# A change to a kernel

A Trainium2 kernel in Tile. Each change is traced through the code before it is run; then its result is given, and at the end why.

## The inputs

From the reference program:

~~~python
D_MODEL = 1024
BATCH = 1
SEQ = 1024
DEPTH = 2
GRID_W = 64
N_HEADS = 16
N_KV_HEADS = 4
HEAD_DIM = D_MODEL // N_HEADS
GROUP = N_HEADS // N_KV_HEADS
Q_BLOCK = 128
ROPE_THETA = 10000.0
ATTN_QKV = N_HEADS * HEAD_DIM + 2 * N_KV_HEADS * HEAD_DIM
GLA_HEADS = 4
GLA_DK = D_MODEL // 2 // GLA_HEADS
GLA_DV = D_MODEL // GLA_HEADS
GLA_QK = GLA_HEADS * GLA_DK
GLA_V = GLA_HEADS * GLA_DV
GATE_RANK = 16
GATE_TAU = 16.0
GLA_CHUNK = 64
GLA_IN = 2 * GLA_QK + 2 * GLA_V + 2 * GATE_RANK
D_FF = 4 * D_MODEL
N_MIXERS = 2
N_ATTN = (DEPTH + 1) // 2
N_GLA = DEPTH // 2
EPS = 1e-6
kernel_name = 'hybrid_gqa_axialrope_bigla_sqrelu'
_drawn_inputs = setup_inputs
def setup_inputs(seed: int = 0) -> dict:
    key = jax.random.key(seed)
    ks = jax.random.split(key, 16)
    nrm = lambda k, shape, fan_in: jax.random.normal(k, shape, jnp.float32) * (fan_in ** -0.5)
    gain = lambda k, shape: 1.0 + 0.05 * jax.random.normal(k, shape, jnp.float32)
    return {
        'x': jax.random.normal(ks[0], (BATCH, SEQ, D_MODEL), jnp.float32),
        'norm_mix': gain(ks[1], (DEPTH, D_MODEL)),
        'norm_mlp': gain(ks[2], (DEPTH, D_MODEL)),
        'attn_w_qkv': nrm(ks[3], (N_ATTN, D_MODEL, ATTN_QKV), D_MODEL),
        'attn_q_norm': gain(ks[4], (N_ATTN, HEAD_DIM)),
        'attn_k_norm': gain(ks[5], (N_ATTN, HEAD_DIM)),
        'attn_w_o': nrm(ks[6], (N_ATTN, N_HEADS * HEAD_DIM, D_MODEL), N_HEADS * HEAD_DIM),
        'gla_w_in': nrm(ks[7], (N_GLA, D_MODEL, GLA_IN), D_MODEL),
        'gla_w_gate_up': nrm(ks[8], (N_GLA, 2, GATE_RANK, GLA_QK), GATE_RANK),
        'gla_b_gate': 0.1 * jax.random.normal(ks[9], (N_GLA, 2, GLA_QK), jnp.float32),
        'gla_out_norm': gain(ks[10], (N_GLA, GLA_DV)),
        'gla_w_o': nrm(ks[11], (N_GLA, GLA_V, D_MODEL), GLA_V),
        'mlp_w_in': nrm(ks[12], (DEPTH, D_MODEL, D_FF), D_MODEL),
        'mlp_w_out': nrm(ks[13], (DEPTH, D_FF, D_MODEL), D_FF),
        'final_norm': gain(ks[14], (D_MODEL,)),
    }
def setup_inputs(seed=0):
    import zlib
    import numpy as np
    out = dict(_drawn_inputs(seed))
    spreads = {}
    factors = {'attn_q_norm': 8.0, 'attn_k_norm': 8.0, 'gla_b_gate': 3.001, 'gla_out_norm': 2.938}
    for name, (base, spread) in spreads.items():
        noise = np.random.default_rng([zlib.crc32(name.encode()), seed]).standard_normal(out[name].shape)
        drawn = base * np.exp(spread * noise) if base else spread * noise
        out[name] = __import__('jax').numpy.asarray(drawn.astype(out[name].dtype))
    for name, factor in factors.items():
        out[name] = (out[name] * factor).astype(out[name].dtype)
    return out
~~~

## The kernel

This version passes the check below.

~~~python
from contextlib import ExitStack
from functools import partial
import concourse.bass as bass
import concourse.tile as tile
from concourse import mybir
from concourse.masks import make_identity
F32 = mybir.dt.float32
F32R = mybir.dt.float32r
AF = mybir.ActivationFunctionType
ALU = mybir.AluOpType
AX = mybir.AxisListType
PSUM = bass.MemoryType.PSUM
DRAM = bass.MemoryType.DRAM
P = 128
D = 1024
S = 1024
KT = D // P
HN = S // 2
HALF = (slice(0, HN), slice(HN, S))
EPS = 1e-6
FF = 4096
NFT = FF // P
FG = 2
NCH = S // P
TW = 132
LEAD = 22
LAG = 3
C_MIX0, C_MLP0, C_MIX1, C_MLP1, C_FIN, C_QA, C_QB, C_KA, C_KB, C_OUT, NCOL = 0, 8, 16, 24, 32, 40, 41, 42, 43, 44, 46
def trunk_kernel(tc, xT, wqk, wv, wo, win0, wout0, gqk, gv, gr, gz, gate, gwo, win1, wout1, cols, rope, cmat, yT):
    nc = tc.nc
    def pool_of(stack, name, bufs=1, side=None):
        return stack.enter_context(tc.tile_pool(name=name, bufs=bufs, side=side, reuse_waits="tile"))
    with ExitStack() as top:
        const = pool_of(top, "const")
        wraw = pool_of(top, "wraw", 2)
        wpool = pool_of(top, "wpool", 3)
        big = pool_of(top, "big", 16)
        tmp = pool_of(top, "tmp")
        psum = top.enter_context(tc.tile_pool(name="psum", bufs=1, space=PSUM))
        dram = top.enter_context(tc.tile_pool(name="dram", bufs=1, space=DRAM))
        nc.scalar.preload_act_table_set("natural_log_exp_and_others")
        colt = const.tile([P, NCOL], F32, name="colt")
        nc.sync.dma_start(out=colt, in_=cols)
        gneg = const.tile([P, NCOL], F32, name="gneg")
        nc.vector.tensor_scalar_mul(gneg, colt, -0.5)
        ident = const.tile([P, P], F32, name="ident")
        make_identity(nc, ident)
        ones_f = const.tile([P, P], F32, name="ones_f")
        nc.vector.memset(ones_f, 1.0)
        ones = const.tile([P, P], F32R, name="ones")
        nc.scalar.copy(out=ones, in_=ones_f)
        epst = const.tile([P, 1], F32, name="epst")
        nc.vector.memset(epst, EPS)
        PS_BUFS = {"a": 4, "b": 2, "c": 2}
        def bank(tag):
            return psum.tile([P, HN], F32, tag=tag, name="ps_" + tag, bufs=PS_BUFS[tag])
        def split(hi, lo, src, leng=None):
            nc.scalar.copy(out=hi, in_=src)
            (leng or nc.vector).tensor_tensor(out=lo, in0=src, in1=hi.bitcast(F32), op=ALU.subtract)
        def load_w(src, pool=None, tag="w"):
            raw = wraw.tile([P, D], F32, tag="raw", name="raw")
            nc.sync.dma_start(out=raw, in_=src)
            pl = pool or wpool
            wh = pl.tile([P, D], F32R, tag=tag + "h", name=tag + "h")
            wl = pl.tile([P, D], F32R, tag=tag + "l", name=tag + "l")
            split(wh, wl, raw)
            return wh, wl
        def mm3(ps, wh, wl, xh, xl, start, stop):
            nc.tensor.matmul(ps, wh, xh, start=start, stop=False)
            nc.tensor.matmul(ps, wh, xl, start=False, stop=False)
            nc.tensor.matmul(ps, wl, xh, start=False, stop=stop)
        def proj(tag, w, x, half):
            ps = bank(tag)
            for k in range(KT):
                ks = slice(k * P, k * P + P)
                mm3(ps, w[0][:, ks], w[1][:, ks], x[0][k][half], x[1][k][half], k == 0, k == KT - 1)
            return ps
        def halves(n):
            return [[None, None] for _ in range(n)]
        def newton(x, eps, out=None):
            r0 = tmp.tile([P, HN], F32, tag="rs_r", name="rs_r")
            nc.scalar.activation(out=r0, in_=x, func=AF.Ln, bias=epst)
            nc.scalar.activation(out=r0, in_=r0, func=AF.Exp, scale=-0.5)
            t = tmp.tile([P, HN], F32, tag="rs_t", name="rs_t")
            nc.vector.tensor_tensor(out=t, in0=r0, in1=r0, op=ALU.mult)
            nc.vector.scalar_tensor_tensor(out=t, in0=x, scalar=eps, in1=t, op0=ALU.add, op1=ALU.mult)
            out = t if out is None else out
            nc.vector.scalar_tensor_tensor(out=out, in0=t, scalar=-3.0, in1=r0, op0=ALU.add, op1=ALU.mult)
            return out
        class SumSquares:
            def __init__(self, eng):
                self.eng, self.acc = eng, None
            def add(self, part):
                sq = tmp.tile([P, HN], F32, tag="sq", name="sq", bufs=2)
                nc.scalar.activation(out=sq, in_=part, func=AF.Square)
                if self.acc is not None:
                    self.eng.tensor_tensor(out=sq, in0=self.acc, in1=sq, op=ALU.add)
                self.acc = sq
            def parts(self):
                ah = tmp.tile([P, HN], F32R, tag="sqh", name="sqh")
                al = tmp.tile([P, HN], F32R, tag="sql", name="sql")
                split(ah, al, self.acc)
                self.acc = ah, al
            def total(self, mat):
                if not isinstance(self.acc, tuple):
                    self.parts()
                ps = bank("c")
                nc.tensor.matmul(ps, mat, self.acc[0], start=True, stop=False)
                nc.tensor.matmul(ps, mat, self.acc[1], start=False, stop=True)
                return ps
            def rms(self, n, out=None):
                x = tmp.tile([P, HN], F32, tag="rs_x", name="rs_x")
                nc.scalar.activation(out=x, in_=self.total(ones), func=AF.Copy, scale=1.0 / n)
                return newton(x, EPS, out)
        def gain_split(h, g, xh, xl, k, half, sums):
            xh[k][half] = big.tile([P, HN], F32R, tag="hi", name="xh")
            xl[k][half] = big.tile([P, HN], F32R, tag="lo", name="xl")
            gk = colt[:, g + k : g + k + 1]
            nc.scalar.activation(out=xh[k][half], in_=h, func=AF.Copy, scale=gk)
            sums.add(h)
            nc.vector.scalar_tensor_tensor(out=xl[k][half], in0=h, scalar=gk, in1=xh[k][half].bitcast(F32), op0=ALU.mult, op1=ALU.subtract)
        def by_token(r, half, rt):
            ps = bank("c")
            for i in range(4):
                nc.tensor.transpose(ps[:, i * P : i * P + P], r[:, i * P : i * P + P], ident)
            nc.scalar.activation(out=rt[:, half * 4 : half * 4 + 4], in_=ps.rearrange("p (a b) -> p a b", b=P)[:, :, 0], func=AF.Copy, scale=-0.5)
        kv_dram = dram.tile([4, P, S], F32, name="kv_dram")
        q_dram = [dram.tile([4, P, S], F32, name=f"q_dram{t}") for t in range(4)]
        with ExitStack() as at:
            right = at.enter_context(ExitStack())
            ph0 = at.enter_context(ExitStack())
            pool = pool_of(ph0, "ph0")
            xh, xl, xr = halves(KT), halves(KT), halves(KT)
            rx = pool.tile([P, 2, HN], F32, name="rx")
            rx2 = pool.tile([P, 2, HN], F32, name="rx2")
            rt = const.tile([P, NCH], F32, name="rt")
            xstack = at.enter_context(ExitStack())
            xpool = pool_of(xstack, "xpool", 16)
            wk = [load_w(wqk[8])]
            for half in range(2):
                for k in range(KT):
                    xr[k][half] = xpool.tile([P, HN], F32, tag="xr", name="xr")
                    nc.sync.dma_start(out=xr[k][half], in_=xT[k][:, HALF[half]])
                if half == 0:
                    wk.append(load_w(wqk[9]))
            for half in range(2):
                sums = SumSquares(nc.vector)
                for k in range(KT):
                    gain_split(xr[k][half], C_MIX0, xh, xl, k, half, sums)
                sums.rms(D, rx[:, half])
                nc.scalar.activation(out=rx2[:, half], in_=rx[:, half], func=AF.Square, scale=0.0625)
                by_token(rx[:, half], half, rt)
            x = (xh, xl)
            xstack.close()
            apool = pool_of(right, "apool", side="right")
            va = apool.tile([P, NCH, 2, 3, 64], F32R, name="va")
            vb = apool.tile([P, NCH, 2, 3, 64], F32R, name="vb")
            kp = pool_of(right, "kp", 2, side="right")
            qps = [pool_of(right, "qp", 1, side="right")]
            sp = pool_of(right, "sp", 2, side="right")
            kst, q1, q2, mx = {}, {}, {}, {}
            def load_k(g):
                a = kp.tile([P, S], F32R, tag="k1", name="k1")
                b = kp.tile([65, S], F32R, tag="k2", name="k2")
                rows = slice(g * 32, g * 32 + 32)
                for i in range(4):
                    nc.sync.dma_start(out=a[i * 32 : i * 32 + 32].bitcast(F32), in_=kv_dram[i, rows])
                for i in range(2):
                    nc.sync.dma_start(out=b[i * 32 : i * 32 + 32].bitcast(F32), in_=kv_dram[i, rows])
                nc.scalar.activation(out=b[64:65], in_=a[64:65].bitcast(F32), func=AF.Copy, scale=0.0, bias=1.0)
                kst[g] = (a, b)
            def load_q(h):
                qp = qps[min(h % 3, 1)]
                a = qp.tile([P, S], F32R, tag="q1", name="q1")
                b = qp.tile([65, S], F32R, tag="q2", name="q2")
                src, rows = q_dram[h // 4], slice((h % 4) * 32, (h % 4) * 32 + 32)
                for i in range(4):
                    nc.sync.dma_start(out=a[i * 32 : i * 32 + 32].bitcast(F32), in_=src[i % 2, rows])
                for i in range(2):
                    nc.sync.dma_start(out=b[i * 32 : i * 32 + 32].bitcast(F32), in_=src[2 + i, rows])
                q1[h], q2[h] = a, b
                mx[h] = sp.tile([P, 16], F32, tag="mx", name="mx")
            def max_step(h, i):
                c, half = i // 2, i % 2
                ps = bank("b")
                nc.tensor.matmul(ps, q1[h][:, c * P : c * P + P], kst[h // 4][0][:, HALF[half]], start=True, stop=True)
                nc.vector.tensor_reduce(out=mx[h][:, half * 8 + c : half * 8 + c + 1], in_=ps, axis=AX.X, op=ALU.max, negate=True)
            def max_end(h):
                m = mx[h]
                nc.vector.tensor_tensor(out=m[:, :8], in0=m[:, :8], in1=m[:, 8:], op=ALU.min)
                pt = bank("b")
                nc.tensor.transpose(pt[:8, :P], m[:, :8], ident)
                row = sp.tile([8, P], F32R, tag="row", name="row")
                nc.scalar.copy(out=row, in_=pt[:8, :P])
                nc.sync.dma_start(out=q2[h][64:65].rearrange("p (a b) -> p a b", a=8).bitcast(F32), in_=row.bitcast(F32))
            tabs = pool.tile([P, 2, S], F32, name="tabs")
            blk = pool.tile([P, P], F32R, name="blk")
            nc.sync.dma_start(out=tabs, in_=rope[:, : 2 * S].rearrange("p (a b) -> p a b", a=2))
            blk_f = pool.tile([P, HN], F32, tag="t2", name="blk_f")[:, :P]
            nc.sync.dma_start(out=blk_f, in_=rope[:, 2 * S :])
            nc.scalar.copy(out=blk, in_=blk_f)
            def qk_tile(t, w=None):
                w = w or [load_w(wqk[2 * t]), load_w(wqk[2 * t + 1])]
                ga, gb = (C_KA, C_KB) if t == 4 else (C_QA, C_QB)
                for half in range(2):
                    pab = [proj("a", w[i], x, half) for i in range(2)]
                    rope_end()
                    sums = SumSquares(nc.vector)
                    for ps in pab:
                        sums.add(ps)
                    ab = []
                    for ps, g, nm in ((pab[0], ga, "qa"), (pab[1], gb, "qb")):
                        u = pool.tile([P, HN], F32, tag=nm, name=nm)
                        nc.scalar.activation(out=u, in_=ps, func=AF.Copy, scale=colt[:, g : g + 1])
                        ab.append(u)
                    sums.parts()
                    rope_late.append(partial(rotate, t, half, sums, *ab))
            rope_late = []
            def rope_end():
                if rope_late:
                    rope_late.pop()()
            def rotate(t, half, sums, a, b):
                sl = HALF[half]
                xq = tmp.tile([P, HN], F32, tag="rs_x", name="rs_x")
                nc.vector.tensor_tensor(out=xq, in0=sums.total(blk), in1=rx2[:, half], op=ALU.mult)
                r = newton(xq, EPS)
                nc.vector.tensor_tensor(out=r, in0=r, in1=rx[:, half], op=ALU.mult)
                cc, ss = tabs[:, 0, sl], tabs[:, 1, sl]
                for i, (u, v, op) in enumerate(((a, b, ALU.subtract), (b, a, ALU.add))):
                    t1 = pool.tile([P, HN], F32, tag="t1", name="t1", bufs=2)
                    t2 = pool.tile([P, HN], F32, tag="t2", name="t2")
                    (nc.gpsimd if i else nc.vector).tensor_tensor(out=t1, in0=u, in1=cc, op=ALU.mult)
                    nc.gpsimd.tensor_tensor(out=t2, in0=v, in1=ss, op=ALU.mult)
                    nc.vector.tensor_tensor(out=t1, in0=t1, in1=t2, op=op)
                    nc.vector.scalar_tensor_tensor(out=t1, in0=t1, scalar=(0.25 if t == 4 else 0.03125), in1=r, op0=ALU.mult, op1=ALU.mult)
                    hi = pool.tile([P, HN], F32R, tag=f"qo{i}", name="qoh")
                    lo = pool.tile([P, HN], F32R, tag=f"qo{2 + i}", name="qol")
                    split(hi, lo, t1)
                    dst = kv_dram if t == 4 else q_dram[t]
                    nc.sync.dma_start(out=dst[i, :, sl], in_=hi.bitcast(F32))
                    nc.sync.dma_start(out=dst[2 + i, :, sl], in_=lo.bitcast(F32))
            def v_tiles():
                wvv = [load_w(wv[i]) for i in range(2)]
                for c in range(NCH):
                    if c == 2:
                        rope_end()
                        ph0.close()
                    ps = bank("a")
                    half, cs = c // 4, slice((c % 4) * P, (c % 4) * P + P)
                    for k in range(KT):
                        ns = slice((k % 4) * 256, (k % 4) * 256 + 256)
                        mm3(ps[:, :256], xh[k][half][:, cs], xl[k][half][:, cs], wvv[k // 4][0][:, ns], wvv[k // 4][1][:, ns], k == 0, k == KT - 1)
                    pv = ps[:, :256].rearrange("p (a b d) -> p a b d", a=2, b=2)
                    for i in range(2):
                        nc.scalar.activation(out=va[:, c, i, ::2], in_=pv[:, i], func=AF.Copy, scale=rt[:, c : c + 1])
                        nc.vector.scalar_tensor_tensor(out=vb[:, c, i, ::2], in0=pv[:, i], scalar=rt[:, c : c + 1], in1=va[:, c, i, ::2].bitcast(F32), op0=ALU.mult, op1=ALU.subtract)
            qk_tile(4, wk)
            qk_tile(0)
            fill = ones_f[:, None, :64].to_broadcast([P, NCH * 2, 64])
            nc.gpsimd.tensor_copy(out=va[:, :, :, 1].rearrange("p c a d -> p (c a) d"), in_=fill)
            nc.gpsimd.tensor_scalar_mul(vb[:, :, :, 1].rearrange("p c a d -> p (c a) d"), fill, 0.0)
            qk_tile(1)
            qk_tile(2)
            qk_tile(3)
            load_k(0)
            load_q(0)
            for i in range(16):
                max_step(0, i)
            max_end(0)
            v_tiles()
            oh, ol = halves(KT), halves(KT)
            pp = pool_of(at, "pp", 4)
            qps.append(pool_of(at, "qp2", 2))
            queue = []
            def scores(h, half, c):
                g, cs, sl = h // 4, slice(c * P, c * P + P), HALF[half]
                ps = bank("a")
                nc.tensor.matmul(ps, kst[g][0][:, cs], q1[h][:, sl], start=True, stop=False)
                nc.tensor.matmul(ps, kst[g][1][:, cs], q2[h][:, sl], start=False, stop=True)
                p = pp.tile([P, HN], F32, tag="p", name="p", bufs=3)
                phh = pp.tile([P, HN], F32R, tag="ph", name="ph")
                pll = pp.tile([P, HN], F32R, tag="pl", name="pl")
                nc.scalar.activation(out=phh, in_=ps, func=AF.Exp)
                nc.scalar.activation(out=p, in_=ps, func=AF.Exp)
                (nc.vector if c % 2 == 0 else nc.gpsimd).tensor_tensor(out=pll, in0=p, in1=phh.bitcast(F32), op=ALU.subtract)
                queue.append((h, half, c, phh, pll))
            def values():
                h, half, c, phh, pll = queue.pop(0)
                g = h // 4
                if c == 0:
                    out_bank[0] = bank("c")
                po = out_bank[0]
                two = slice(g % 2, g % 2 + 2)
                mm3(po, va[:, c, g // 2, two].rearrange("p a d -> p (a d)"), vb[:, c, g // 2, two].rearrange("p a d -> p (a d)"),
                    phh, pll, c == 0, c == NCH - 1)
                if c < NCH - 1:
                    return
                if h % 2 == 0:
                    oh[h // 2][half] = big.tile([P, HN], F32R, tag="hi", name="oh")
                    ol[h // 2][half] = big.tile([P, HN], F32R, tag="lo", name="ol")
                dst_h, dst_l = oh[h // 2][half], ol[h // 2][half]
                r0 = tmp.tile([P, HN], F32, tag="rs_r", name="r0")
                tt = tmp.tile([P, HN], F32, tag="rs_t", name="tt")
                top_, bot = slice(0, 64), slice(64, P)
                orow, srow = (bot, top_) if g % 2 else (top_, bot)
                nc.scalar.activation(out=r0[srow], in_=po[srow], func=AF.Ln)
                nc.scalar.activation(out=r0[srow], in_=r0[srow], func=AF.Exp, scale=-1.0)
                nc.vector.tensor_tensor(out=tt[srow], in0=po[srow], in1=r0[srow], op=ALU.mult)
                nc.vector.scalar_tensor_tensor(out=tt[orow], in0=tt[srow], scalar=-2.0, in1=r0[srow], op0=ALU.add, op1=ALU.mult)
                nc.vector.scalar_tensor_tensor(out=r0[orow], in0=po[orow], scalar=-1.0, in1=tt[orow], op0=ALU.mult, op1=ALU.mult)
                rows = bot if h % 2 else top_
                nc.scalar.copy(out=dst_h[rows], in_=r0[orow])
                src = r0
                if rows != orow:
                    nc.scalar.copy(out=tt[rows], in_=r0[orow])
                    src = tt
                nc.vector.tensor_tensor(out=dst_l[rows], in0=src[rows], in1=dst_h[rows].bitcast(F32), op=ALU.subtract)
            out_bank = [None]
            unit = 16
            for step in range(256):
                h = step // 16
                scores(h, step // 8 % 2, step % 8)
                while unit < min(256, step + LEAD):
                    n, i = unit // 16, unit % 16
                    if i == 0:
                        if n % 4 == 0:
                            load_k(n // 4)
                        load_q(n)
                    max_step(n, i)
                    if i == 15:
                        max_end(n)
                    unit += 1
                if len(queue) > LAG:
                    values()
            while queue:
                values()
            right.close()
        h_dram = dram.tile([KT, P, S], F32, name="h_dram")
        def layer_rest(w, src, o, gcol, win, wout, last):
            with ExitStack() as ph:
                nn = pool_of(ph, "nn")
                hp = pool_of(ph, "hp")
                pool = pool_of(ph, "mlpp", 3)
                ht = halves(KT)
                x = halves(KT), halves(KT)
                rm = [None, None]
                def mid_norm(half, sums):
                    rm[half] = sums.rms(D, wpool.tile([P, HN], F32, tag="ro", name="rm", bufs=2))
                late = None
                for half in range(2):
                    sums = SumSquares(nc.vector if half else nc.gpsimd)
                    for m in range(KT):
                        if late and m == 4:
                            mid_norm(*late)
                        wm = load_w(w[m])
                        xr = nn.tile([P, HN], F32, tag="xn", name="xr", bufs=2)
                        nc.sync.dma_start(out=xr, in_=src[m][:, HALF[half]])
                        ps = proj("a", wm, o, half)
                        h = ht[m][half] = hp.tile([P, HN], F32, name=f"h{m}_{half}")
                        nc.vector.tensor_tensor(out=h, in0=ps, in1=xr, op=ALU.add)
                        gain_split(h, gcol, *x, m, half, sums)
                    late = half, sums
                w1, hid = {}, {}
                def hidden(f, half):
                    if half == 0:
                        w1[f] = load_w(win[f])
                        hid[f] = [pool.tile([P, S], F32R, tag=t, name=t) for t in ("hh", "hl")]
                    sl = HALF[half]
                    ps = proj("a", w1[f], x, half)
                    r = nn.tile([P, HN], F32, tag="xn", name="r", bufs=2)
                    nc.vector.scalar_tensor_tensor(out=r, in0=ps, scalar=0.0, in1=rm[half], op0=ALU.max, op1=ALU.mult)
                    sq = nn.tile([P, HN], F32, tag="r2", name="r2", bufs=2)
                    nc.scalar.activation(out=sq, in_=r, func=AF.Square, scale=0.5)
                    split(hid[f][0][:, sl], hid[f][1][:, sl], sq)
                todo = [(0, 0), (1, 0), (2, 0), (0, 1), (1, 1), (2, 1)] + [(f, half) for f in range(3, NFT) for half in range(2)]
                for f0 in range(0, NFT, FG):
                    while todo and todo[0][0] < f0 + FG or (f0 + FG - 1, 1) in todo:
                        if late and todo[0] == (0, 1):
                            mid_norm(*late)
                            late = None
                        hidden(*todo.pop(0))
                    ws = [load_w(wout[f], pool, "v") for f in range(f0, f0 + FG)]
                    final = f0 + FG == NFT
                    if final:
                        xo, ro = (halves(KT), halves(KT)), [None, None]
                    for half in range(2):
                        sl = HALF[half]
                        sums = SumSquares(nc.vector if last else nc.gpsimd)
                        for m in range(KT):
                            if final and half and m == 5 and not last:
                                norm_of(0, late)
                            ms = slice(m * P, m * P + P)
                            ps = bank("a" if final and m % 3 < 2 else "b")
                            for i in range(FG):
                                mm3(ps, ws[i][0][:, ms], ws[i][1][:, ms], hid[f0 + i][0][:, sl], hid[f0 + i][1][:, sl], i == 0, i == FG - 1)
                            h = ht[m][half]
                            nc.vector.tensor_tensor(out=h, in0=ps, in1=h, op=ALU.add)
                            if final and last:
                                sums.add(h)
                            elif final:
                                gain_split(h, C_MIX1, *xo, m, half, sums)
                                nc.sync.dma_start(out=h_dram[m][:, sl], in_=h)
                        early, late = late, sums
                        def norm_of(half, sums):
                            ro[half] = sums.rms(D, wpool.tile([P, HN], F32, tag="ro", name="ro", bufs=2))
                if last:
                    norm_of(0, early)
                    norm_of(1, late)
                    for half in range(2):
                        for k in range(KT):
                            h = ht[k][half]
                            nc.scalar.activation(out=h, in_=h, func=AF.Copy, scale=gneg[:, C_FIN + k : C_FIN + k + 1])
                            (nc.gpsimd if k % 3 == 2 else nc.vector).tensor_tensor(out=h, in0=h, in1=ro[half], op=ALU.mult)
                            nc.sync.dma_start(out=yT[k][:, HALF[half]], in_=h)
                return xo, ro, partial(norm_of, 1, late)
        x, rg, norm_end = layer_rest(wo, xT, (oh, ol), C_MLP0, win0, wout0, False)
        og_dram = dram.tile([2, KT, P, S], F32, name="og_dram")
        with ExitStack() as ph:
            xh, xl = x
            g1 = pool_of(ph, "g1")
            gc = pool_of(ph, "gc")
            g2 = pool_of(ph, "g2", 2)
            cm = gc.tile([P, 2 * TW + 2 * P], F32, name="cm")
            nc.sync.dma_start(out=cm, in_=cmat)
            tmat = cm[:, : 2 * TW].rearrange("p (d n) -> p d n", d=2)
            mask = cm[:, 2 * TW : 2 * TW + P].bitcast(mybir.dt.uint32)
            diag = cm[:, 2 * TW + P :]
            zt = gc.tile([33, S], F32, name="zt")
            rt = gc.tile([P, NCH], F32, name="rt")
            nc.vector.memset(zt[32:33], 1.0)
            def log_sigmoid(ps, out=None):
                e = g2.tile([P, HN], F32, tag="ls_e", name="ls_e")
                nc.scalar.activation(out=e, in_=ps, func=AF.Abs)
                nc.scalar.activation(out=e, in_=e, func=AF.Exp, scale=-1.0)
                nc.scalar.activation(out=e, in_=e, func=AF.Ln, bias=1.0)
                o = e if out is None else out
                nc.vector.scalar_tensor_tensor(out=o, in0=ps, scalar=0.0, in1=e, op0=ALU.min, op1=ALU.subtract)
                return o
            def in_proj(hd, wz=None, late=None):
                gt = g2.tile([33, 256], F32, tag="gt", name="gt", bufs=1)
                nc.sync.dma_start(out=gt, in_=gate[:, hd])
                kt = g2.tile([P, S], F32, tag="kt", name="kt")
                qt = g2.tile([P, S], F32, tag="qt", name="qt", bufs=1)
                wk = load_w(gqk[2 * hd + 1])
                wq = load_w(gqk[2 * hd]) if wz else None
                def feat(t, w, half, scale, n=P):
                    nc.vector.scalar_tensor_tensor(
                        out=t[:n, HALF[half]], in0=proj("b", w, x, half)[:n], scalar=-0.5 * scale, in1=rg[half][:n],
                        op0=ALU.mult, op1=ALU.mult)
                for half in range(2):
                    if wz:
                        if half:
                            norm_end()
                        feat(zt, wz, half, 1.0, 32)
                        feat(qt, wq, half, P ** -0.5)
                    feat(kt, wk, half, 1.0)
                    if half == 0 and late:
                        late()
                if wz:
                    for half in range(2):
                        by_token(rg[half], half, rt)
                lg = g1.tile([P, NCH, 256], F32, tag="lg", name="lg")
                def logits(c):
                    ps = bank("b")
                    for i in range(2):
                        nc.tensor.matmul(ps[:, i * 256 : i * 256 + 256], zt[:, (c + i) * P : (c + i + 1) * P], gt, start=True, stop=True)
                    log_sigmoid(ps, lg[:, c : c + 2].rearrange("p a b -> p (a b)"))
                wvv = [load_w(gv[2 * hd + i]) for i in range(2)]
                v = g2.tile([P, NCH, 256], F32, tag="v", name="v")
                for c in range(NCH - 1, -1, -1):
                    half, cs = c // 4, slice((c % 4) * P, (c % 4) * P + P)
                    if c % 2:
                        logits(c - 1)
                    ps = bank("b")
                    for k in range(KT):
                        ns = slice((k % 4) * 256, (k % 4) * 256 + 256)
                        mm3(ps[:, :256], xh[k][half][:, cs], xl[k][half][:, cs], wvv[k // 4][0][:, ns], wvv[k // 4][1][:, ns], k == 0, k == KT - 1)
                    nc.scalar.activation(out=v[:, c], in_=ps[:, :256], func=AF.Copy, scale=rt[:, c : c + 1])
                if not wz:
                    wq = load_w(gqk[2 * hd])
                    for half in range(2):
                        feat(qt, wq, half, P ** -0.5)
                return qt, kt, lg, v
            def silu_r(hd):
                sr = []
                for e in range(2):
                    w = load_w(gr[2 * hd + e])
                    t = g1.tile([P, S], F32, tag=f"sr{e}", name=f"sr{e}")
                    for half in range(2):
                        ps = proj("b", w, x, half)
                        y = t[:, HALF[half]]
                        nc.vector.scalar_tensor_tensor(out=y, in0=ps, scalar=-0.5, in1=rg[half], op0=ALU.mult, op1=ALU.mult)
                        ls = log_sigmoid(y)
                        nc.scalar.activation(out=ls, in_=ls, func=AF.Exp)
                        nc.vector.tensor_tensor(out=y, in0=y, in1=ls, op=ALU.mult)
                    sr.append(t)
                return sr
            def sweep_back(qt, kt, lg, v):
                qe = g1.tile([P, NCH, 2, P], F32, tag="qe", name="qe")
                am = g1.tile([P, NCH, P], F32, tag="am", name="am")
                sb_ = g1.tile([P, NCH, 256], F32, tag="sb", name="sb")
                kf = g1.tile([P, NCH, P], F32, tag="kf", name="kf")
                ex = g1.tile([P, NCH, 2, 4], F32, tag="ex", name="ex")
                st = None
                for c in range(NCH - 1, -1, -1):
                    cs = slice(c * P, c * P + P)
                    pb = bank("a")
                    for d in range(2):
                        nc.tensor.matmul(pb[:, d * TW : d * TW + TW], lg[:, c, d * P : d * P + P], tmat[:, d], start=True, stop=True)
                    b = pb[:, : 2 * TW].rearrange("p (d n) -> p d n", d=2)
                    nc.scalar.activation(out=ex[:, c], in_=b[:, :, P:], func=AF.Exp)
                    e1 = g2.tile([P, 2, P], F32, tag="e1", name="e1")
                    e2 = g2.tile([P, 2, P], F32, tag="e2", name="e2")
                    nc.scalar.activation(out=e2, in_=b[:, :, :P], func=AF.Exp, scale=-1.0)
                    nc.scalar.activation(out=e1, in_=b[:, :, :P], func=AF.Exp)
                    ke = g2.tile([P, 2, P], F32, tag="ke", name="ke")
                    nc.vector.tensor_tensor(out=ke, in0=e2, in1=kt[:, None, cs].to_broadcast([P, 2, P]), op=ALU.mult)
                    nc.vector.tensor_tensor(out=qe[:, c], in0=e1, in1=qt[:, None, cs].to_broadcast([P, 2, P]), op=ALU.mult)
                    pa = bank("a")
                    for d in range(2):
                        nc.tensor.transpose(pa[:, 256 + d * P : 384 + d * P], ke[:, d], ident)
                    for d in range(2):
                        nc.tensor.matmul(pa[:, d * P : d * P + P], ke[:, d], qe[:, c, d], start=True, stop=True)
                    kn = g2.tile([P, P], F32, tag="kn", name="kn")
                    nc.scalar.copy(out=kn, in_=pa[:, 384:])
                    if c < NCH - 1:
                        nc.scalar.copy(out=kf[:, c], in_=pa[:, 256:384])
                    nc.scalar.copy(out=am[:, c], in_=pa[:, :P])
                    nc.vector.copy_predicated(am[:, c], mask, pa[:, P : 2 * P])
                    nc.gpsimd.tensor_tensor(out=am[:, c], in0=am[:, c], in1=diag, op=ALU.mult)
                    if c < NCH - 1:
                        nc.vector.tensor_scalar(out=sb_[:, c], in0=st, scalar1=ex[:, c, 1, 0:1], scalar2=None, op0=ALU.mult)
                    if c > 0:
                        pk = bank("a")
                        nc.tensor.matmul(pk[:, :256], kn, v[:, c], start=True, stop=True)
                        n = g2.tile([P, 256], F32, tag="st", name="st")
                        nc.scalar.activation(out=n, in_=pk[:, :256], func=AF.Copy, scale=ex[:, c, 1, 1:2])
                        if st is not None:
                            nc.vector.scalar_tensor_tensor(out=n, in0=st, scalar=ex[:, c, 1, 2:3], in1=n, op0=ALU.mult, op1=ALU.add)
                        st = n
                return qe, am, sb_, kf, ex
            def gate_out(hd, half, sr, po):
                sl = HALF[half]
                sums = SumSquares(nc.vector)
                for e in range(2):
                    sums.add(po[e])
                r = sums.rms(256)
                for e in range(2):
                    y = tmp.tile([P, HN], F32, tag="sq", name="y", bufs=2)
                    nc.vector.scalar_tensor_tensor(out=y, in0=po[e], scalar=gneg[:, C_OUT + e : C_OUT + e + 1], in1=r, op0=ALU.mult, op1=ALU.mult)
                    nc.vector.tensor_tensor(out=y, in0=y, in1=sr[e][:, sl], op=ALU.mult)
                    if hd == 3:
                        k = 2 * hd + e
                        gh[k][half] = big.tile([P, HN], F32R, tag="hi", name="og")
                        gl[k][half] = big.tile([P, HN], F32R, tag="lo", name="og")
                        split(gh[k][half], gl[k][half], y)
                        continue
                    yh = tmp.tile([P, HN], F32R, tag="sqh", name="yh")
                    yl = tmp.tile([P, HN], F32R, tag="sql", name="yl")
                    split(yh, yl, y)
                    nc.sync.dma_start(out=og_dram[0, 2 * hd + e, :, sl], in_=yh.bitcast(F32))
                    nc.sync.dma_start(out=og_dram[1, 2 * hd + e, :, sl], in_=yl.bitcast(F32))
            def sweep_out(hd, v, sr, qe, am, sb_, kf, ex):
                st, late = None, None
                for half in range(2):
                    po = [bank("a") for _ in range(2)]
                    for ci in range(4):
                        if late and ci == 2:
                            late()
                        c = half * 4 + ci
                        if c < NCH - 1:
                            pk = bank("c")
                            nc.tensor.matmul(pk[:, :256], kf[:, c], v[:, c], start=True, stop=True)
                        if st is not None:
                            sf = g2.tile([P, 256], F32, tag="sf", name="sf", bufs=1)
                            nc.vector.tensor_scalar(out=sf, in0=st, scalar1=ex[:, c, 0, 0:1], scalar2=None, op0=ALU.mult)
                        for e in range(2):
                            es = slice(e * P, e * P + P)
                            o = po[e][:, ci * P : ci * P + P]
                            nc.tensor.matmul(o, v[:, c, es], am[:, c], start=True, stop=False)
                            if c < NCH - 1:
                                nc.tensor.matmul(o, sb_[:, c, es], qe[:, c, 1], start=False, stop=st is None)
                            if st is not None:
                                nc.tensor.matmul(o, sf[:, es], qe[:, c, 0], start=False, stop=True)
                        if c < NCH - 1:
                            n = g2.tile([P, 256], F32, tag="stf", name="stf")
                            nc.scalar.activation(out=n, in_=pk[:, :256], func=AF.Copy, scale=ex[:, c, 0, 1:2])
                            if st is not None:
                                nc.vector.scalar_tensor_tensor(out=n, in0=st, scalar=ex[:, c, 0, 2:3], in1=n, op0=ALU.mult, op1=ALU.add)
                            st = n
                    late = partial(gate_out, hd, half, sr, po)
                return late
            cur = in_proj(0, load_w(gz))
            late = None
            gh, gl = halves(KT), halves(KT)
            for hd in range(4):
                qt, kt, lg, v = cur
                core = sweep_back(qt, kt, lg, v)
                sr = silu_r(hd)
                if hd == 3:
                    for half in range(2):
                        for k in range(6):
                            for i, dst, tag in ((0, gh, "hi"), (1, gl, "lo")):
                                dst[k][half] = big.tile([P, HN], F32R, tag=tag, name="og")
                                nc.sync.dma_start(out=dst[k][half].bitcast(F32), in_=og_dram[i, k, :, HALF[half]])
                late = sweep_out(hd, v, sr, *core)
                if hd + 1 < 4:
                    cur = in_proj(hd + 1, late=late)
                else:
                    late()
        layer_rest(gwo, h_dram, (gh, gl), C_MLP1, win1, wout1, True)
def _layout(inp):
    import numpy as np
    f = lambda a: np.ascontiguousarray(np.asarray(a, dtype=np.float32))
    g = lambda n: np.asarray(inp[n])
    def tiles(w):
        m = w.shape[1] // P
        return f(w.reshape(KT, P, m, P).transpose(2, 1, 0, 3).reshape(m, P, D))
    def moving(w):
        return f(w.reshape(2, 4, P, 256).transpose(0, 2, 1, 3).reshape(2, P, D))
    out = {"xT": f(g("x")[0].T.reshape(KT, P, S))}
    w = g("attn_w_qkv")[0]
    a, i = np.meshgrid(np.arange(2), np.arange(16), indexing="ij")
    dim = (a * 32 + i).reshape(-1)
    cq = []
    for t in range(4):
        for part in (0, 16):
            cq.append(np.concatenate([(4 * t + j) * 64 + dim + part for j in range(4)]))
    for part in (0, 16):
        cq.append(np.concatenate([1024 + j * 64 + dim + part for j in range(4)]))
    out["wqk"] = tiles(w[:, np.concatenate(cq)])
    out["wv"] = moving(w[:, 1280:])
    out["wo"] = tiles(g("attn_w_o")[0])
    out["win0"] = tiles(g("mlp_w_in")[0])
    out["wout0"] = f(g("mlp_w_out")[0].reshape(NFT, P, D))
    gi = g("gla_w_in")[0]
    out["gqk"] = tiles(gi[:, np.concatenate([np.arange(P) + o + hd * P for hd in range(4) for o in (0, 512)])])
    out["gv"] = f(np.concatenate([moving(gi[:, 1024 + hd * 256 : 1280 + hd * 256]) for hd in range(4)]))
    out["gr"] = tiles(gi[:, 2048:3072])
    z = np.zeros((D, P), np.float32)
    z[:, :32] = gi[:, 3072:]
    out["gz"] = tiles(z)[0]
    gu, bg = g("gla_w_gate_up")[0], g("gla_b_gate")[0]
    gate = np.zeros((33, 4, 2, P), np.float32)
    for d in range(2):
        gate[d * 16 : d * 16 + 16, :, d] = gu[d].reshape(16, 4, P)
        gate[32, :, d] = bg[d].reshape(4, P)
    out["gate"] = f(gate.reshape(33, 4, 256))
    out["gwo"] = tiles(g("gla_w_o")[0])
    out["win1"] = tiles(g("mlp_w_in")[1])
    out["wout1"] = f(g("mlp_w_out")[1].reshape(NFT, P, D))
    cols = np.zeros((P, NCOL), np.float32)
    for c, v in ((C_MIX0, g("norm_mix")[0]), (C_MLP0, g("norm_mlp")[0]), (C_MIX1, g("norm_mix")[1]),
                 (C_MLP1, g("norm_mlp")[1]), (C_FIN, g("final_norm")), (C_OUT, g("gla_out_norm")[0])):
        cols[:, c : c + len(v) // P] = v.reshape(-1, P).T
    for c, v in ((C_QA, g("attn_q_norm")[0]), (C_KA, g("attn_k_norm")[0])):
        cols[:, c] = np.tile(v[dim], 4)
        cols[:, c + 1] = np.tile(v[dim + 16], 4)
    out["cols"] = cols
    inv = (10000.0 ** (-np.arange(0, 32, 2, dtype=np.float64) / 32)).astype(np.float32)
    t = np.arange(S)
    ang = np.stack([inv[:, None] * (t // 64).astype(np.float32), inv[:, None] * (t % 64).astype(np.float32)])
    ang = np.tile(ang.reshape(32, S), (4, 1)).astype(np.float64)
    blk = np.kron(np.eye(4), np.ones((32, 32)))
    out["rope"] = f(np.concatenate([np.cos(ang), np.sin(ang), blk], 1))
    j, t = np.meshgrid(np.arange(P), np.arange(P), indexing="ij")
    jj = np.arange(P)[:, None]
    full = np.ones((P, 1))
    cf = np.concatenate([(j <= t) * 1.0 - (j <= 63), jj <= 63, jj > 63, full, full], 1) / 16
    cb = np.concatenate([(j >= t) * 1.0 - (j >= 64), jj >= 64, jj < 64, full, full], 1) / 16
    mask = (j > t).astype(np.uint32).view(np.float32)
    out["cmat"] = np.ascontiguousarray(np.concatenate([f(cf), f(cb), mask, f(1.0 + np.eye(P))], 1))
    return out
_OUT = (KT, P, S)
def kernel(**inputs):
    import numpy as _np
    import concourse.bacc as _bacc
    import concourse.tile as _tile
    from concourse import mybir as _mybir
    from concourse.bass_utils import run_bass_kernel_spmd as _run
    nc = _bacc.Bacc("TRN2", target_bir_lowering=False, num_devices=1)
    arrays, args = {}, []
    for name, a in _layout(inputs).items():
        arrays[f"in_{name}_dram"] = a
        args.append(nc.dram_tensor(f"in_{name}_dram", a.shape, _mybir.dt.from_np(a.dtype), kind="ExternalInput").ap())
    args.append(nc.dram_tensor("out_dram", _OUT, F32, kind="ExternalOutput").ap())
    with _tile.TileContext(nc) as tc:
        trunk_kernel(tc, *args)
    r = _run(nc, [arrays], core_ids=[0])
    return _np.ascontiguousarray(r.results[0]["out_dram"].reshape(D, S).T).reshape(1, S, D)
~~~

## The check

Each version is built for the chip and then run in the instruction-level simulator with its race detector on. The run must end, and the outputs must be finite and agree with the reference within bounds. A version can fail by a data race, a semaphore race, a deadlock, NaN or inf, wrong values, a read of memory that it has not written, or a refusal by the build. The simulator fills memory that was never written with NaN and refuses most reads of bytes that still belong to an earlier tile. Tile gives a tile its slot at its first write; tiles of one tag take their slots in the order in which the code first writes them, while other ready work may be reordered; a deadlock over slots is found when the kernel is built.

## Change 1, to the kernel above

~~~diff
--- before.py
+++ after.py
@@ -90,15 +90,15 @@
         class SumSquares:
             def __init__(self, eng):
                 self.eng, self.acc = eng, None
-            def add(self, part):
-                sq = tmp.tile([P, HN], F32, tag="sq", name="sq", bufs=2)
+            def add(self, part, sq=None):
+                sq = sq or tmp.tile([P, HN], F32, tag="sq", name="sq", bufs=2)
                 nc.scalar.activation(out=sq, in_=part, func=AF.Square)
                 if self.acc is not None:
                     self.eng.tensor_tensor(out=sq, in0=self.acc, in1=sq, op=ALU.add)
                 self.acc = sq
-            def parts(self):
-                ah = tmp.tile([P, HN], F32R, tag="sqh", name="sqh")
-                al = tmp.tile([P, HN], F32R, tag="sql", name="sql")
+            def parts(self, ah=None, al=None):
+                ah = ah or tmp.tile([P, HN], F32R, tag="sqh", name="sqh")
+                al = al or tmp.tile([P, HN], F32R, tag="sql", name="sql")
                 split(ah, al, self.acc)
                 self.acc = ah, al
             def total(self, mat):
@@ -112,12 +112,13 @@
                 x = tmp.tile([P, HN], F32, tag="rs_x", name="rs_x")
                 nc.scalar.activation(out=x, in_=self.total(ones), func=AF.Copy, scale=1.0 / n)
                 return newton(x, EPS, out)
-        def gain_split(h, g, xh, xl, k, half, sums):
+        def gain_split(h, g, xh, xl, k, half, sums=None):
             xh[k][half] = big.tile([P, HN], F32R, tag="hi", name="xh")
             xl[k][half] = big.tile([P, HN], F32R, tag="lo", name="xl")
             gk = colt[:, g + k : g + k + 1]
             nc.scalar.activation(out=xh[k][half], in_=h, func=AF.Copy, scale=gk)
-            sums.add(h)
+            if sums:
+                sums.add(h)
             nc.vector.scalar_tensor_tensor(out=xl[k][half], in0=h, scalar=gk, in1=xh[k][half].bitcast(F32), op0=ALU.mult, op1=ALU.subtract)
         def by_token(r, half, rt):
             ps = bank("c")
@@ -144,14 +145,22 @@
                 if half == 0:
                     wk.append(load_w(wqk[9]))
             for half in range(2):
-                sums = SumSquares(nc.vector)
                 for k in range(KT):
-                    gain_split(xr[k][half], C_MIX0, xh, xl, k, half, sums)
-                sums.rms(D, rx[:, half])
+                    gain_split(xr[k][half], C_MIX0, xh, xl, k, half)
+            x = (xh, xl)
+            xsums = [SumSquares(nc.gpsimd) for _ in range(2)]
+            def x_squares(half):
+                for k in range(KT):
+                    xsums[half].add(xr[k][half], xr[k][half])
+                xsums[half].parts(*[pool.tile([P, HN], F32R, tag=f"qo{2 * half + i}", name="xsq") for i in range(2)])
+            def x_norm(half):
+                xsums[half].rms(D, rx[:, half])
                 nc.scalar.activation(out=rx2[:, half], in_=rx[:, half], func=AF.Square, scale=0.0625)
-                by_token(rx[:, half], half, rt)
-            x = (xh, xl)
+            x_squares(0)
+            x_squares(1)
             xstack.close()
+            hooks = [lambda: None, partial(x_norm, 0), partial(x_norm, 1)]
+            hooks += [partial(by_token, rx[:, half], half, rt) for half in range(2)]
             apool = pool_of(right, "apool", side="right")
             va = apool.tile([P, NCH, 2, 3, 64], F32R, name="va")
             vb = apool.tile([P, NCH, 2, 3, 64], F32R, name="vb")
@@ -204,6 +213,8 @@
                 ga, gb = (C_KA, C_KB) if t == 4 else (C_QA, C_QB)
                 for half in range(2):
                     pab = [proj("a", w[i], x, half) for i in range(2)]
+                    if hooks:
+                        hooks.pop(0)()
                     rope_end()
                     sums = SumSquares(nc.vector)
                     for ps in pab:
@@ -242,9 +253,12 @@
             def v_tiles():
                 wvv = [load_w(wv[i]) for i in range(2)]
                 for c in range(NCH):
-                    if c == 2:
+                    if c == 1:
                         rope_end()
                         ph0.close()
+                    for i in range(3 * c - 6, 3 * c - 3):
+                        if 0 <= i < 16:
+                            max_step(0, i)
                     ps = bank("a")
                     half, cs = c // 4, slice((c % 4) * P, (c % 4) * P + P)
                     for k in range(KT):
@@ -264,9 +278,6 @@
             qk_tile(3)
             load_k(0)
             load_q(0)
-            for i in range(16):
-                max_step(0, i)
-            max_end(0)
             v_tiles()
             oh, ol = halves(KT), halves(KT)
             pp = pool_of(at, "pp", 4)
~~~

### Trace

1. The hunks, in order.
 - `SumSquares.add` and `parts` accept target tiles; without them the `tmp` tags `sq`, `sqh`, `sql` serve as before.
 - `gain_split` may omit `sums`.
 - The x section: squares are formed in place in the `xr` tiles on GpSimd, the split goes to `ph0` tags `qo0`..`qo3`, and `x_norm` and `by_token` become five `hooks`.
 - `qk_tile` pops one hook after each pair of projections.
 - `v_tiles` closes `ph0` at c == 1 and runs `max_step(0, i)` for `range(3 * c - 6, 3 * c - 3)`.
 - Before `v_tiles()`, three lines go: the loop of `max_step(0, i)`, its header, and `max_end(0)`.

2. In-place squares. `xsums[half].add(xr[k][half], xr[k][half])` makes the activation read and write one tile, elementwise at one address. Does `gain_split` still see the raw values? Its copy and its `scalar_tensor_tensor` for all 16 tiles are traced earlier, so the write after read is a tracked dependency. For k = 0, `acc` becomes `xr[0]`; for k = 1, GpSimd adds `xr[0]` into `xr[1]`; for k = 7, `xr[7]` holds the total. All operands are SBUF, which GpSimd may access. `parts` reads `xr[7]` before `xstack.close()`. Values agree with the old sum up to rounding.

3. Tags `qo0`..`qo3`, one slot each. Half 0 puts its hi and lo in `qo0`, `qo1`; half 1 in `qo2`, `qo3`. Their reader is `total(ones)` inside `x_norm`. Hooks by trip: (t4, half 0) no-op; (t4, half 1) `x_norm(0)`; (t0, half 0) `x_norm(1)`; (t0, half 1) and (t1, half 0) `by_token`.
 In (t4, half 1), `rope_end()` emits `rotate(4, 0)` right after `x_norm(0)`. There `lo` uses `f"qo{2 + i}"`, so it wants `qo2`, which still holds half 1's squares, whose reader comes one trip later in the code. Is that a cycle?

4. Following it: `rotate`'s write to `qo2` waits for the first of the two matmuls of `x_norm(1)`. Those need a bank of tag "c" (two buffers): the order is `x_norm(0)`, `rotate(4, 0)`, `x_norm(1)`. The third takes the first's bank, freed by the Copy into `rs_x`, which lies before any `qo2` write. The two matmuls need nothing that `rotate(4, 0)` writes to `qo2`.
 The projections of (t0, half 0) take "a" banks 5 and 6 of a four-slot tag, freed by the squares and `u` copies of (t4, half 0); those do not wait for `qo2` either. The tag `qa` for (t4, half 1) waits for `rotate(4, 0)`'s multiplies. For i = 1 those need a `t1` slot (two buffers, the second free) and `t2`, whose previous tile is freed by the subtract of `t2` from `t1` before the split. So none of them hangs on the blocked subtract, provided other ready work may overtake it, which it may. No cycle shows.

5. Order of the norms. `rotate(4, 0)` reads `rx2[:, 0]` and `rx[:, 0]`, written by `x_norm(0)` just before. `rotate(4, 1)` runs at (t0, half 0) after `x_norm(1)` in that same trip. `rt` is filled by hooks 4 and 5 at (t0, half 1) and (t1, half 0), well before `v_tiles` uses `rt[:, c : c + 1]`. All five hooks are spent by ten trips, and `ph0.close()` at c == 1 follows `rope_end()`, the last `rotate`. That place closes.

6. `max_step` counts: c = 0 gives -6..-4 and c = 1 gives -3..-1, both filtered out; c = 2 gives 0..2; c = 4 gives 6..8; c = 6 gives 12..14; c = 7 gives 15, with 16 and 17 filtered. All sixteen run, so `mx[0]` is complete in its 16 columns. Each uses a "b" bank, which `v_tiles` otherwise leaves alone.

7. The removed `max_end(0)`: where does it reappear? The added lines in `v_tiles` hold only `max_step(0, i)`; the rest of that function and the lines after `v_tiles()` show no such call. The main loop begins with `unit = 16`, so `n, i = unit // 16, unit % 16` starts at n = 1; `max_end(n)` is reached for n = 1..15 only. `max_end(0)` is thus never executed.

8. What depended on it: the sole writer of row 64 of `q2[0]` is `nc.sync.dma_start(out=q2[h][64:65]..., in_=row...)` inside `max_end`. `load_q(0)` fills only rows 0 to 63: `for i in range(2)` writes `b[i * 32 : i * 32 + 32]`. At step 0, `scores(0, 0, 0)` issues `nc.tensor.matmul(ps, kst[g][1][:, cs], q2[h][:, sl], start=False, stop=True)`, whose operands are `[65, 128]` and `[65, 512]`. Row 64 of `kst[0][1]` is the written constant 1.0, so row 64 of `q2[0]`, the negated maximum, is streamed though nothing wrote it. No zero hides it.

9. What those bytes hold. Left side, roughly, in KiB per partition: wraw 8, wpool 28, big 64, tmp 14, const near 2, `ph0` near 35, so `xpool` (16 tiles of 2 KiB) lies at about 150 to 183. From the right, the Trainium skill on SBUF gives about 208 KiB usable: apool 24, kp 16, then `qp` 8 at about 160 to 168. So `q2[0]` sits over old `xr` tiles, written on all 128 partitions, now closed. Row 64 of the slot therefore still belongs to an earlier tile, and the read is of the refused kind. Were the placement different, the bytes would be never written and hold NaN; either is a read of data not written for this tile.

10. Weighing. The hook rearrangement, the in-place squares and the `qo` reuse close. The missing `max_end(0)` is certain on every schedule and met at the first `scores` call, before any output exists. The forecast is a refused read of row 64 of `q2[0]` by the second scores matmul, with NaN in the exponentials as the less likely way for it to be reported.

Verdict before the run: it reads memory that it has not written, or goes out of bounds (chance of passing: 2 in 100).

### Result

The version read memory that it had not written, or went out of bounds.

~~~text
RuntimeError: Attempt to read data for sbuf tensor q2_1333 (id: 270) accessed memory that's potentially conflicting with
  - xr_137 (line 143, 
~~~

## Trying a fix

Steps 7 to 9 found this fault: the removed `max_end(0)` returned nowhere, so row 64 of head 0's `q2` stays unwritten. The message's `q2_1333` (id 270) is likely that tile, and `xr_137` (line 143) an old x tile beneath it; the message is cut there.

~~~diff
--- before.py
+++ after.py
@@ -280,4 +280,5 @@
             load_q(0)
             v_tiles()
+            max_end(0)
             oh, ol = halves(KT), halves(KT)
             pp = pool_of(at, "pp", 4)
~~~

After `v_tiles()` all sixteen `max_step(0, i)` have filled `mx[0]`, so `max_end(0)` writes row 64 before `scores(0, 0, 0)` reads it. It adds one "b" bank use and one `row` tile with two buffers, both freed by their own readers, and no new space. The build got past slot allocation, which speaks against a cycle over `qo2`. What remains is a fault in later code that the early stop hid; that is unlikely, since heads 1 to 15 are handled as before. Chance of passing: 93 in 100.

The patched version passed the check.

The run confirms that `max_end(0)` after `v_tiles()` closes the refused read and that no further fault showed in the simulator; the patched version was not run on a chip. The patch cures the fault and keeps every hunk's aim. It gives up only an earlier place in code order: the call could also stand in `v_tiles` at c = 7, directly after `max_step(0, 15)`.

## Why change 1 failed

The deciding rule is the check's: most reads of bytes that still belong to an earlier tile are refused, and this read was. In the original kernel, `max_end(0)` stood before `v_tiles()`, so the row was written before any score. That the second scores matmul is the reader is likely; the printed message does not name the instruction.

A chip could be harmed: by the code, head 0's scores would be shifted by what the slot still holds, here squares of x or their running sums left in an `xr` tile, instead of the negated maximum, so the `Exp` could overflow (not run).

The trace in hindsight. Steps 7 and 8 decided it, and they hold. Step 1 is false in one clause: the squares are formed by `nc.scalar.activation`, on ScalarE, and GpSimd only adds them; the verdict does not rest on it. Step 9 assumed how pools are laid from the two sides, and the message's `xr_137` bears that out. Its last case is too narrow: at another place the bytes could also belong to a different earlier tile, not only be never written; the verdict does not rest on it. The patched version keeps the in-place squares, the `qo0` to `qo3` reuse and the hooks, so the doubt of a cycle over slots in steps 3 and 4 is settled by the build, and the other doubts of steps 2 to 5 for the simulator only.

To carry over. When a change moves a prologue's loop into another function, check that the call finishing it moves too, and that every row of the tile the first consumer reads still has a writer, here the 65th row of `q2[0]`.
